# Rescheduling the splits of weight units into high and low parts across the slots of ScalarE and VectorE

A Trainium2 kernel in raw Bass, reviewed for correctness before it was run.

## The reference

~~~python
import jax, jax.numpy as jnp
from jax import lax
import numpy as np
D_MODEL = 1024
BATCH = 1
SEQ = 512
DEPTH = 1
ATT_HEADS = 8
ATT_HEAD_DIM = 64
ATT_WIDTH = ATT_HEADS * ATT_HEAD_DIM
ROPE_FRACTION_DIV = 4
ATT_ROPE_DIM = ATT_HEAD_DIM // ROPE_FRACTION_DIV
ROPE_THETA = 500000.0
IDX_HEADS = 4
IDX_DIM = 64
IDX_ROPE_DIM = IDX_DIM // ROPE_FRACTION_DIV
TOPK_MAX = 256
Q_BLOCK = 128
RET_HEADS = 4
RET_QK_DIM = 64
RET_V_DIM = 128
RET_QK_WIDTH = RET_HEADS * RET_QK_DIM
RET_V_WIDTH = RET_HEADS * RET_V_DIM
RET_CHUNK = 128
RET_THETA = 10000.0
MIX_WIDTH = ATT_WIDTH + RET_V_WIDTH
SPLITS = (ATT_WIDTH, ATT_WIDTH, ATT_WIDTH, ATT_WIDTH,
          IDX_HEADS * IDX_DIM, IDX_DIM, IDX_HEADS,
          RET_QK_WIDTH, RET_QK_WIDTH, RET_V_WIDTH, RET_V_WIDTH)
IN_WIDTH = 4 * ATT_WIDTH + IDX_HEADS * IDX_DIM + IDX_DIM + IDX_HEADS + 2 * RET_QK_WIDTH + 2 * RET_V_WIDTH
EPS = 1e-6
kernel_name = "hymba_dsa_retention_gated_layer"
def rms_norm(x, g):
    xf = x.astype(jnp.float32)
    y = xf * lax.rsqrt(jnp.mean(xf * xf, axis=-1, keepdims=True) + EPS)
    return (y * g.astype(jnp.float32)).astype(x.dtype)
def rotary(x, pos, rot_dim, theta):
    half = rot_dim // 2
    inv = 1.0 / (theta ** (jnp.arange(half, dtype=jnp.float32) / half))
    ang = pos.astype(jnp.float32)[:, None] * inv[None, :]
    cos = jnp.cos(ang)[:, None, :]
    sin = jnp.sin(ang)[:, None, :]
    xr = x[..., :rot_dim].astype(jnp.float32)
    x1, x2 = xr[..., :half], xr[..., half:]
    rot = jnp.concatenate([x1 * cos - x2 * sin, x2 * cos + x1 * sin], axis=-1).astype(x.dtype)
    return jnp.concatenate([rot, x[..., rot_dim:]], axis=-1)
def dsa_attention(q, k, v, q_idx, k_idx, w_idx, topk):
    B, S, H, hd = q.shape
    n_blocks = S // Q_BLOCK
    s_pos = jnp.arange(S)
    k_idx_f = k_idx.astype(jnp.float32)
    def block(i):
        start = i * Q_BLOCK
        qb = lax.dynamic_slice_in_dim(q, start, Q_BLOCK, axis=1)
        qib = lax.dynamic_slice_in_dim(q_idx, start, Q_BLOCK, axis=1)
        wb = lax.dynamic_slice_in_dim(w_idx, start, Q_BLOCK, axis=1)
        t = start + jnp.arange(Q_BLOCK)
        logits = jnp.einsum('bqhd,bsd->bqhs', qib.astype(jnp.float32), k_idx_f) * (IDX_DIM ** -0.5)
        score = jnp.einsum('bqh,bqhs->bqs', wb.astype(jnp.float32) * (IDX_HEADS ** -0.5),
                           jax.nn.relu(logits))
        causal = s_pos[None, :] <= t[:, None]
        score = jnp.where(causal[None], score, -jnp.inf)
        _, sel = lax.top_k(score, topk)
        valid = sel <= t[None, :, None]
        kg = jax.vmap(lambda kb, ib: kb[ib])(k, sel)
        vg = jax.vmap(lambda vb, ib: vb[ib])(v, sel)
        att = jnp.einsum('bqhd,bqkhd->bhqk', qb.astype(jnp.float32),
                         kg.astype(jnp.float32)) * (hd ** -0.5)
        att = jnp.where(valid[:, None], att, -jnp.inf)
        p = jax.nn.softmax(att, axis=-1)
        out = jnp.einsum('bhqk,bqkhd->bqhd', p, vg.astype(jnp.float32))
        return out.astype(q.dtype)
    outs = lax.map(block, jnp.arange(n_blocks))
    return outs.transpose(1, 0, 2, 3, 4).reshape(B, S, H, hd)
def retention(q, k, v):
    B, S, H, dk = q.shape
    dv = v.shape[-1]
    C = RET_CHUNK
    N = S // C
    gamma = 1.0 - 2.0 ** (-5.0 - jnp.arange(H, dtype=jnp.float32))
    log_g = jnp.log(gamma)
    qf = q.astype(jnp.float32).reshape(B, N, C, H, dk)
    kf = (k.astype(jnp.float32) * (dk ** -0.5)).reshape(B, N, C, H, dk)
    vf = v.astype(jnp.float32).reshape(B, N, C, H, dv)
    idx = jnp.arange(C, dtype=jnp.float32)
    diff = idx[:, None] - idx[None, :]
    decay = jnp.where(diff[None] >= 0,
                      jnp.exp(log_g[:, None, None] * jnp.maximum(diff, 0.0)[None]), 0.0)
    scores = jnp.einsum('bnihd,bnjhd->bnhij', qf, kf) * decay[None, None]
    inner = jnp.einsum('bnhij,bnjhe->bnihe', scores, vf)
    zeta = jnp.exp(log_g[:, None] * (C - 1.0 - idx)[None, :])
    kv = jnp.einsum('bnjhd,hj,bnjhe->bnhde', kf, zeta, vf)
    g_chunk = jnp.exp(log_g * C)[None, :, None, None]
    def step(state, kv_n):
        return state * g_chunk + kv_n, state
    _, r_prev = lax.scan(step, jnp.zeros((B, H, dk, dv), jnp.float32), kv.transpose(1, 0, 2, 3, 4))
    r_prev = r_prev.transpose(1, 0, 2, 3, 4)
    xi = jnp.exp(log_g[:, None] * (idx + 1.0)[None, :])
    cross = jnp.einsum('bnihd,hi,bnhde->bnihe', qf, xi, r_prev)
    out = (inner + cross).reshape(B, S, H, dv)
    out = out * lax.rsqrt(jnp.mean(out * out, axis=-1, keepdims=True) + EPS)
    return out.astype(q.dtype)
def setup_inputs(seed: int = 0) -> dict:
    key = jax.random.key(seed)
    kx, kg, kin, kout, kf = jax.random.split(key, 5)
    x = jax.random.normal(kx, (BATCH, SEQ, D_MODEL), jnp.float32)
    norm_gain = 1.0 + 0.02 * jax.random.normal(kg, (DEPTH, D_MODEL), jnp.float32)
    w_in = jax.random.normal(kin, (DEPTH, D_MODEL, IN_WIDTH), jnp.float32) * (D_MODEL ** -0.5)
    w_out = jax.random.normal(kout, (DEPTH, MIX_WIDTH, D_MODEL), jnp.float32) * (MIX_WIDTH ** -0.5)
    final_gain = 1.0 + 0.02 * jax.random.normal(kf, (D_MODEL,), jnp.float32)
    return {"x": x, "norm_gain": norm_gain, "w_in": w_in, "w_out": w_out, "final_gain": final_gain}
def reference(x, norm_gain, w_in, w_out, final_gain):
    B, S, _ = x.shape
    pos = jnp.arange(S)
    topk = min(TOPK_MAX, S // 4)
    split_points = np.cumsum(SPLITS)[:-1].tolist()
    h = x
    for layer in range(DEPTH):
        u = rms_norm(h, norm_gain[layer])
        z = jnp.einsum('bsd,de->bse', u, w_in[layer])
        (q_a, k_a, v_a, g_a, q_i, k_i, w_i, q_r, k_r, v_r, g_r) = jnp.split(z, split_points, axis=-1)
        q_a = rotary(q_a.reshape(B, S, ATT_HEADS, ATT_HEAD_DIM), pos, ATT_ROPE_DIM, ROPE_THETA)
        k_a = rotary(k_a.reshape(B, S, ATT_HEADS, ATT_HEAD_DIM), pos, ATT_ROPE_DIM, ROPE_THETA)
        v_a = v_a.reshape(B, S, ATT_HEADS, ATT_HEAD_DIM)
        q_i = rotary(q_i.reshape(B, S, IDX_HEADS, IDX_DIM), pos, IDX_ROPE_DIM, ROPE_THETA)
        k_i = rotary(k_i.reshape(B, S, 1, IDX_DIM), pos, IDX_ROPE_DIM, ROPE_THETA)[:, :, 0, :]
        y_a = dsa_attention(q_a, k_a, v_a, q_i, k_i, w_i, topk).reshape(B, S, ATT_WIDTH)
        y_a = y_a * jax.nn.silu(g_a)
        q_r = rotary(q_r.reshape(B, S, RET_HEADS, RET_QK_DIM), pos, RET_QK_DIM, RET_THETA)
        k_r = rotary(k_r.reshape(B, S, RET_HEADS, RET_QK_DIM), pos, RET_QK_DIM, RET_THETA)
        v_r = v_r.reshape(B, S, RET_HEADS, RET_V_DIM)
        y_r = retention(q_r, k_r, v_r).reshape(B, S, RET_V_WIDTH)
        y_r = y_r * jax.nn.silu(g_r)
        mix = jnp.concatenate([y_a, y_r], axis=-1)
        h = h + jnp.einsum('bse,ed->bsd', mix, w_out[layer])
    return rms_norm(h, final_gain)
_drawn_inputs = setup_inputs
def setup_inputs(seed=0):
    import zlib
    import numpy as np
    out = dict(_drawn_inputs(seed))
    spreads = {}
    factors = {'norm_gain': 2.987, 'final_gain': 2.874}
    for name, (base, spread) in spreads.items():
        noise = np.random.default_rng([zlib.crc32(name.encode()), seed]).standard_normal(out[name].shape)
        drawn = base * np.exp(spread * noise) if base else spread * noise
        out[name] = __import__('jax').numpy.asarray(drawn.astype(out[name].dtype))
    for name, factor in factors.items():
        out[name] = (out[name] * factor).astype(out[name].dtype)
    return out
~~~

## The kernel before

This version passed the check below.

Parts that the change does not touch are left out, as marked.

~~~python
from contextlib import ExitStack
import numpy as np
import concourse.bass as bass
from concourse import mybir
F32 = mybir.dt.float32
F32R = mybir.dt.float32r
ALU = mybir.AluOpType
ACT = mybir.ActivationFunctionType
P = 128
SEQ, D_MODEL = 512, 1024
MT = SEQ // P
KT = D_MODEL // P
HEADS, HD = 8, 64
ATT_W = HEADS * HD
IDX_HEADS, IDX_DIM = 4, 64
ROPE_HALF = HD // 4 // 2
ROPE_THETA = 500000.0
TOPK = min(256, SEQ // 4)
RH, RQK, RV = 4, 64, 128
RET_THETA = 10000.0
RET_HALF = RQK // 2
EPS = 1e-6
MASKED = -1e30
TAKEN = -3e38
NEVER = -2e38
IDX_W = IDX_HEADS * IDX_DIM + IDX_DIM + IDX_HEADS
BASE = 4 * ATT_W
CHUNKS = [("idx", BASE, IDX_W), ("q", 0, ATT_W), ("k", ATT_W, ATT_W), ("v", 2 * ATT_W, ATT_W),
          ("ret_qk", BASE + IDX_W, 2 * RH * RQK),
          ("ret_v", BASE + IDX_W + 2 * RH * RQK, RH * RV),
          ("ret_gate", BASE + IDX_W + 2 * RH * RQK + RH * RV, RH * RV),
          ("att_gate", 3 * ATT_W, ATT_W)]
NCH = len(CHUNKS)
CW = 512
OUT_CH = D_MODEL // CW
KH = KT // 2
KQ = 2
QS = KT // KQ
UNITS = QS * (NCH + OUT_CH)
RAW, RING = 3, 6
GROUPS = NCH * MT
OUT_GROUPS = OUT_CH * MT
C_V, C_RQK, C_RV, C_RG, C_AG = 3, 4, 5, 6, 7
ATT0 = MT * C_RQK
PAIRS = HEADS // 2
STEPS = MT * PAIRS
RET0 = MT * C_RG
TOPK0 = 5
ROUNDS = TOPK // 8
WARM_UP = 7
TAB = {}
_at = 0
for _n, _w in (("att_cos", MT * ROPE_HALF), ("att_sin", MT * 2 * ROPE_HALF),
               ("ret_cos", MT * RET_HALF), ("ret_sin", MT * 2 * RET_HALF), ("decay", RH * P),
               ("xi", 2 * P), ("zeta", RH), ("g_chunk", 2), ("causal", P)):
    TAB[_n] = (_at, _at + _w)
    _at += _w
TAB_W = _at
def tables():
    t = np.zeros((P, TAB_W), np.float32)
    def put(name, a):
        lo, hi = TAB[name]
        t[:, lo:hi] = np.asarray(a, np.float32).reshape(P, hi - lo)
    def rope(half, theta):
        inv = np.float32(1.0) / (np.float32(theta) ** (np.arange(half, dtype=np.float32) / np.float32(half)))
        ang = (np.arange(SEQ, dtype=np.float32)[:, None] * inv[None, :]).astype(np.float32).astype(np.float64)
        c = np.cos(ang).reshape(MT, P, half).transpose(1, 0, 2)
        s = np.sin(ang).reshape(MT, P, half).transpose(1, 0, 2)
        return c, np.stack([-s, s], axis=2)
    c, s = rope(ROPE_HALF, ROPE_THETA)
    put("att_cos", c), put("att_sin", s)
    c, s = rope(RET_HALF, RET_THETA)
    put("ret_cos", c), put("ret_sin", s)
    log_g = np.log((1.0 - 2.0 ** (-5.0 - np.arange(RH))).astype(np.float32)).astype(np.float64)
    i = np.arange(P, dtype=np.float64)
    diff = i[None, :] - i[:, None]
    decay = np.where(diff[None] >= 0, np.exp(log_g[:, None, None] * np.maximum(diff, 0)), 0.0)
    put("decay", decay.transpose(1, 0, 2) * RQK ** -0.5)
    xi = np.exp(log_g[:, None] * (i + 1.0)[None, :])
    put("xi", np.repeat(xi.reshape(2, 2, P), RQK, axis=1).transpose(1, 0, 2))
    put("zeta", (np.exp(log_g[:, None] * (P - 1.0 - i)[None, :]) * RQK ** -0.5).T)
    put("g_chunk", np.repeat(np.exp(log_g * P).reshape(2, 2), RQK, axis=1).T)
    put("causal", np.where(i[None, :] <= i[:, None], 0.0, MASKED))
    return t
def unit_source(u, w_in, w_out):
    c = u // QS
    if c < NCH:
        _, c0, w = CHUNKS[c]
        src = w_in[0]
    else:
        c0, w, src = CW * (c - NCH), CW, w_out[0]
    k0 = KQ * (u % QS)
    return src[k0 * P:(k0 + KQ) * P, c0:c0 + w].rearrange("(k p) c -> p k c", p=P), w
def splits_at(slot):
    u = QS * (slot // MT + 1)
    return [x for x in {0: [u], 1: [u + 1], 3: [u + 2, u + 3]}.get(slot % MT, []) if x < UNITS]
def steps_before_mix(m):
    return min(STEPS, GROUPS - 2 + m - ATT0)
def block_split_at(slot):
    if slot == ATT0 - 3:
        return 0
    s = slot + 1 - ATT0
    return s // PAIRS if 0 < s < STEPS and s % PAIRS == 0 else None
def rounds_at(slot):
    done = 0
    for g in range(TOPK0, slot + 1):
        n = min(4 if g <= 8 else 3 if g <= 12 else 2, ROUNDS * (MT - 1) - done)
        done += n
    return range(done - n, done) if slot >= TOPK0 else range(0)
def transposed(g):
    c = g // MT
    if g < 0 or g >= GROUPS or c not in (0, 1, 2, C_RQK):
        return None
    return g if c < 3 else g - MT
def hymba_layer(nc, x, norm_gain, w_in, w_out, final_gain, table, out):
    with ExitStack() as ctx:
        def sb(name, shape, dt=F32):
            return ctx.enter_context(nc.sbuf_tensor(name, shape, dt))
        def sem(name):
            return ctx.enter_context(nc.semaphore(name))
        tab = sb("tab", [P, TAB_W])
        ident_t = sb("ident_t", [P, P])
        ident = ident_t[:, :]
        xT_hi = sb("xT_hi", [P, KT, SEQ], F32R)
        xT_lo = sb("xT_lo", [P, KT, SEQ], F32R)
        w_raw = sb("w_raw", [P, RAW, KQ * CW])
        w_hi = sb("w_hi", [P, RING, KQ * CW], F32R)
        w_lo = sb("w_lo", [P, RING, KQ * CW], F32R)
        with nc.sbuf_tensor("k_stack", [P, HEADS, SEQ], F32R) as k_stack:
            pass
        x_h = sb("x_h", [P, MT, D_MODEL])
        x_in, h_out = x_h, x_h
        qT = sb("qT", [P, PAIRS, SEQ])
        q_hl = sb("q_hl", [P, HEADS, P], F32R)
        q_lh = sb("q_lh", [P, HEADS, P], F32R)
        with nc.sbuf_tensor("idx_stack", [P, IDX_HEADS + 2, SEQ], F32R) as idx_stack:
            idx_q, idx_kh, idx_kl = idx_stack[:, 0:IDX_HEADS, :], idx_stack[:, IDX_HEADS, :], idx_stack[:, IDX_HEADS + 1, :]
        retT = sb("retT", [P, 6, SEQ])
        qrT, krT, qxT = retT[:, 0:2, :], retT[:, 2:4, :], retT[:, 4:6, :]
        v_att = sb("v_att", [P, MT, ATT_W])
        v_ret = sb("v_ret", [P, MT, RH * RV])
        kz = sb("kz", [P, MT, RH * RQK])
        zt = sb("zt", [P, 2, CW])
        w_idx = sb("w_idx", [P, MT, IDX_HEADS])
        keys = [None] + [sb(f"keys{b}", [P, (b + 1) * P]) for b in range(1, MT)]
        top8 = sb("top8", [P, 8])
        work = sb("work", [P, 4, SEQ])
        prob = work[:, 0:2, :]
        probT = work[:, 2:4, :]
        mix = sb("mix", [P, MT, 2 * ATT_W])
        th = sb("th", [P, CW])
        tmp = sb("tmp", [P, CW])
        rope_a, rope_b = th, tmp
        junk = sb("junk", [P, CW])
        st_sb = sb("st_sb", [P, RH * P])
        state = zt[:, :, :].rearrange("p n (a e) -> p n a e", a=2)
        small = sb("small", [P, 128])
        gain_rows = st_sb[0:KT, 0:P]
        gain = small[:, 0:8]
        ssq, rstd, half_rstd = small[:, 8:12], small[:, 12:16], small[:, 16:20]
        row_max = small[:, 20:22]
        neg_max = small[:, 22:24]
        den = small[:, 24:40].rearrange("p (b h) -> p b h", b=2)
        rden, acoef = small[:, 40:48], small[:, 48:56]
        ret_ms, ret_r, rcoef = small[:, 56:60], small[:, 60:64], small[:, 64:68]
        out_ms, out_ms1, out_rstd = small[:, 68:76], small[:, 76:80], small[:, 80:84]
        minus_half, ms_eps = small[:, 84:88], small[:, 88:92]
        x_again = retT[:, 0:4, :]
        fgain = retT[:, 4:6, :].rearrange("p a c -> p (a c)")
        bank = [ctx.enter_context(nc.psum_tensor(f"bank{i}", [P, 512], F32)) for i in range(8)]
        proj_ps, score_ps, trans_ps, att_ps, mid_ps = bank[0:2], bank[2:4], bank[4:6], bank[6], bank[7]
        idx_ps = bank[2:6]
        warm_up_zero, x0_left, tab_in, x_loaded, gain_in = sem("warm_up_zero"), sem("x0_left"), sem("tab_in"), [sem(f"x_in{m}") for m in range(MT)], sem("gain_in")
        raw_in = [sem(f"raw_in{i}") for i in range(RAW)]
        again_in, fgain_in, stored = [sem(f"again_in{i}") for i in range(4)], sem("fgain_in"), sem("stored")
        ident_zero, ident_done = sem("ident_zero"), sem("ident_done")
# ... lines 177 to 190 left out
        def T(name):
            lo, hi = TAB[name]
            return tab[:, lo:hi]
        def x_part(m):
            return KQ if m == 0 else KH
        def x_parts(m, k):
            return (0 if m == 0 else KT // KQ + 2 * (m - 1)) + k // x_part(m) + 1
        def x_ps(m, k):
            b = {0: 2, 1: 6, 2: 2, 3: 4}[m] + k // x_part(m)
            return bank[b][:, (k % x_part(m)) * P:(k % x_part(m) + 1) * P]
        block = ctx.enter_context(nc.Block())
        def cols(b):
            return (b + 1) * P
        @block.sync
        def _(sp):
# ... lines 206 to 209 left out
            sp.dma_start(x_in[:, 0, CW:], x[0, 0:P, CW:]).then_inc(x_loaded[0], 16)
            for u in range(UNITS):
                src, w = unit_source(u, w_in, w_out)
                if u >= RAW:
# ... lines 214 to 216 left out
                if u == 1:
                    load_x(1)
                if u == QS - 1:
                    load_x(2)
                    load_x(3)
# ... lines 222 to 238 left out
        def _(pe):
            pe.wait_ge(warm_up_zero, 1)
            for i in range(WARM_UP):
                pe.matmul(proj_ps[0][:, 0:P], th[:, 0:P], th[:, 0:P], start=True, stop=True)
            pe.wait_ge(ident_done, 1)
            pe.wait_ge(gain_in, 16)
            pe.transpose(mid_ps[:, 0:KT], gain_rows, ident[0:KT, 0:KT]).then_inc(gain_t, 1)
            def transpose_x(m):
                pe.wait_ge(x_loaded[m] if m else x0_left, 16)
                for k in range(KT):
                    if m == 0 and k == KH:
                        pe.wait_ge(x_loaded[0], 16)
                    if k == 0 and m == 1:
                        pe.wait_ge(gain_ok, 1)
                    if k == 0 and m >= 2:
                        pe.wait_ge(xlo_done, KT)
                    mm = pe.transpose(x_ps(m, k), x_in[:, m, k * P:(k + 1) * P], ident)
# ... lines 256 to 258 left out
            def proj(g, q):
                c, m = g // MT, g % MT
                u, w = QS * c + q, CHUNKS[c][2] if c < NCH else CW
                if q == 0:
                    if 2 <= g < MT * C_RG + 2:
# ... lines 264 to 278 left out
                for kk in range(KQ):
                    k = KQ * q + kk
                    xh, xl = (t[:, k, m * P:(m + 1) * P] for t in (xT_hi, xT_lo))
                    first, last = k == 0, k == KT - 1
                    pe.matmul(o, xh, hi[:, kk, 0:w], start=first, stop=False)
                    pe.matmul(o, xh, lo[:, kk, 0:w], start=False, stop=False)
                    mm = pe.matmul(o, xl, hi[:, kk, 0:w], start=False, stop=last)
                if q == QS - 1:
                    mm.then_inc(proj_done, 1)
                elif m == MT - 1:
                    mm.then_inc(w_used, 1)
            def transpose_group(g):
                i = transposed(g)
                if i is None:
                    return
                pe.wait_ge(rope_done, i + 1)
                if i == 0:
# ... lines 296 to 304 left out
            def index_logits(b):
                pe.wait_ge(idx_lo_done, b + 1)
                for h in range(IDX_HEADS):
# ... lines 308 to 312 left out
                    q, o = idx_q[:, h, b * P:(b + 1) * P], idx_ps[h][:, 0:cols(b)]
                    pe.matmul(o, q, idx_kh[:, 0:cols(b)], start=True, stop=False)
                    pe.matmul(o, q, idx_kl[:, 0:cols(b)], start=False, stop=True).then_inc(idx_mm, 1)
            def values(s):
                b, p = s // PAIRS, s % PAIRS
                if p == 0 and b >= 1:
                    pe.wait_ge(y_att_psum, b)
                for hh in range(2):
# ... lines 321 to 338 left out
            def scores(s):
# ... lines 340 to 342 left out
                for hh in range(2):
# ... lines 344 to 347 left out
                    h, o = 2 * p + hh, score_ps[hh][:, 0:cols(b)]
                    pe.matmul(o, q_hl[:, h, :], k_stack[:, h, 0:cols(b)], start=True, stop=False)
                    pe.matmul(o, q_lh[:, h, :], k_stack[:, h, 0:cols(b)], start=False, stop=True).then_inc(qk_done, 1)
            def ret_scores(n, hh):
                r = slice(64 * hh, 64 * hh + 64)
# ... lines 353 to 358 left out
                for h in (hh, hh + 2):
                    mm = pe.matmul(mid_ps[:, h * P:(h + 1) * P], krT[r, h // 2, n * P:(n + 1) * P],
                                   qrT[r, h // 2, n * P:(n + 1) * P], start=True, stop=True)
                mm.then_inc(st_mm, 1)
            def ret_kv(n):
                pe.wait_ge(st_evac, n + 1)
                for h in range(RH):
                    r = 64 * (h % 2)
                    mm = pe.matmul(mid_ps[r:r + 64, (h // 2) * RV:(h // 2 + 1) * RV],
                                   kz[:, n, h * RQK:(h + 1) * RQK], v_ret[:, n, h * RV:(h + 1) * RV],
                                   start=True, stop=True)
                mm.then_inc(kv_mm, 1)
            def ret_out(n):
                pe.wait_ge(st_evac, n + 1)
                pe.wait_ge(state_step, RH * min(n + 1, MT - 1))
                for p in range(2):
                    if n:
                        pe.matmul(mid_ps[:, 2 * p * RV:2 * (p + 1) * RV], qxT[:, p, n * P:(n + 1) * P],
                                  state[:, (n - 1) % 2, p, :], start=True, stop=False)
                    for h in (2 * p, 2 * p + 1):
                        mm = pe.matmul(mid_ps[:, h * RV:(h + 1) * RV], st_sb[:, h * P:(h + 1) * P],
# ... lines 380 to 392 left out
            for g in range(GROUPS + OUT_GROUPS):
                proj(g, 0)
                proj(g, 1)
                if g == 0:
                    transpose_x(1)
                if g >= RET0 + 1 and (g - RET0) % 2 == 1 and (g - RET0) // 2 < MT - 1:
                    ret_kv((g - RET0) // 2)
                if 0 <= g - (GROUPS - 1) < MT:
# ... lines 401 to 410 left out
                if 0 <= g - ATT0 - 2 < STEPS:
                    values(g - ATT0 - 2)
                if retention and (g - RET0) % 2 == 0:
                    ret_scores((g - RET0) // 2, 0)
                if 0 <= g - ATT0 - 1 < STEPS:
                    transpose_probs(g - ATT0 - 1)
                if retention and (g - RET0) % 2 == 0:
                    ret_scores((g - RET0) // 2, 1)
                if 0 <= g - ATT0 < STEPS:
                    scores(g - ATT0)
                if retention and (g - RET0) % 2:
                    n = (g - RET0) // 2
                    if n == 1:
# ... lines 424 to 426 left out
        def _(act):
            def split_hi(u):
                w = unit_source(u, w_in, w_out)[1]
                act.wait_ge(raw_in[u % RAW], 16 * (u // RAW + 1))
                if u >= RING:
                    c, q = (u - RING) // QS, (u - RING) % QS
                    if q == QS - 1:
                        act.wait_ge(proj_done, MT * (c + 1))
                    else:
                        act.wait_ge(w_used, (QS - 1) * c + q + 1)
                s, d = (t.rearrange("p (k c) -> p k c", k=KQ)[:, :, 0:w] for t in (w_raw[:, u % RAW, :], w_hi[:, u % RING, :]))
                act.activation(d, s, ACT.Copy).then_inc(whi_done, 1)
# ... lines 439 to 451 left out
            act.wait_ge(gain_ok, 1)
            for u in range(QS):
                x_hi(0, range(KQ * u, KQ * (u + 1)))
                split_hi(u)
            x_hi(1)
            square_x(0)
# ... lines 458 to 481 left out
                        act.wait_ge(rgate_done, i)
                    else:
                        act.wait_ge(rope_done, 4 * MT)
                    act.activation(th[:, :], src[:, :], ACT.Tanh, scale=half_rstd[:, m:m + 1]).then_inc(tanh_done, 1)
            def transposed_out(g):
                i = transposed(g)
                if i is None:
                    return
                c, m = g // MT, g % MT
                t = slice(m * P, (m + 1) * P)
                act.wait_ge(t_done, i + 1)
                if c == 0:
                    for hh in range(2):
                        act.activation(idx_q[0:64, hh::2, t], mid_ps[64 * hh:64 * hh + 64, 0:2 * P].rearrange(
                            "p (a t) -> p a t", a=2), ACT.Copy)
                    act.activation(idx_kh[:, t], mid_ps[:, 2 * P:3 * P], ACT.Copy).then_inc(t_evac, 1)
                    return
                if c == 2:
                    if i == 2 * MT:
                        act.wait_ge(xt_done, x_parts(MT - 1, KT - 1))
                        act.wait_ge(sq_odd, 2)
                    for hh in range(2):
                        ins = act.activation(k_stack[0:64, hh::2, t], mid_ps[64 * hh:64 * hh + 64, :].rearrange(
                            "p (a t) -> p a t", a=PAIRS), ACT.Copy)
                    ins.then_inc(t_evac, 1)
                    return
                if i == 3 * MT:
                    act.wait_ge(idx_mm, IDX_HEADS * (MT - 1))
                src = mid_ps[:, :].rearrange("p (a t) -> p a t", a=4)
                dst = {1: qT, C_RQK: retT[:, 0:4, :]}[c][:, :, t]
                act.activation(dst, src, ACT.Copy).then_inc(t_evac, 1)
            def relus(b):
                for h in range(IDX_HEADS):
                    n = IDX_HEADS * (b - 1) + h
                    act.wait_ge(idx_mm, n + 1)
                    if b >= 2:
                        act.wait_ge(score_step, 5 * (b - 2) + h + 1)
                    act.activation(work[:, h, 0:cols(b)], idx_ps[h][:, 0:cols(b)], ACT.Relu).then_inc(relu_done, 1)
            def block_q_hi(b):
                if b:
                    act.wait_ge(qk_done, HEADS * b)
                for dst, r in ((q_hl, 0), (q_lh, 64)):
                    for hh in range(2):
                        ins = act.activation(dst[r:r + 64, hh::2, :], qT[64 * hh:64 * hh + 64, :, b * P:(b + 1) * P], ACT.Copy)
                ins.then_inc(q_hi_done, 1)
            def exps(s):
                b, p = s // PAIRS, s % PAIRS
                act.wait_ge(negmax_done, s + 1)
                if p == 0 and b >= 2:
                    act.wait_ge(y_att_psum, b - 1)
                for hh in range(2):
                    pr = prob[:, hh, 0:cols(b)]
                    act.activation(pr, pr, ACT.Exp, bias=neg_max[:, hh:hh + 1], scale=HD ** -0.5,
                                   accum_out=den[:, b % 2, 2 * p + hh:2 * p + hh + 1]).then_inc(exp_done, 1)
            def probT_out(s):
                b = s // PAIRS
                for hh in range(2):
                    act.wait_ge(pt_done, 2 * s + hh + 1)
                    if s >= 1:
                        act.wait_ge(pv_done, s)
                    elif hh == 0:
                        act.wait_ge(score_step, 5 * (MT - 1))
                    act.activation(probT[:, hh, 0:cols(b)], trans_ps[hh][:, 0:cols(b)], ACT.Copy).then_inc(pt_evac, 1)
            def ret_squares(n):
                act.wait_ge(ret_mm, n + 1)
                if n == 0:
                    act.wait_ge(warmed, 1)
                for h in range(RH):
                    if h == 0 and n:
                        act.wait_ge(ret_step, 3 * n)
                        act.wait_ge(ret_sq, RH * n)
                    act.activation(junk[:, h * RV:(h + 1) * RV], mid_ps[:, h * RV:(h + 1) * RV], ACT.Square, scale=RV ** -0.5,
                                   accum_out=ret_ms[:, h:h + 1]).then_inc(ret_sq, 1)
            def mix_hi(m):
                act.wait_ge(proj_done, GROUPS - MT + m + 1)
                for half in range(2):
                    act.wait_ge(mixT_mm, 2 * m + half + 1)
                    act.activation(xT_hi[:, KH * half:KH * (half + 1), m * P:(m + 1) * P],
                                   trans_ps[half][:, :].rearrange("p (k t) -> p k t", k=KH), ACT.Copy).then_inc(mixhi_done, 1)
            for g in range(GROUPS + OUT_GROUPS):
                if g:
                    for u in splits_at(g):
                        split_hi(u)
                if 0 <= g - (GROUPS - 1) < MT:
                    mix_hi(g - (GROUPS - 1))
                transposed_out(g - 2)
                if g < GROUPS:
                    project_out(g)
                if g == 0:
                    x_hi(3)
                    split_hi(QS)
                if MT <= g < 2 * MT - 1:
                    relus(g - MT + 1)
                if 0 <= g - ATT0 - 1 < STEPS:
                    probT_out(g - ATT0 - 1)
                if 0 <= g - ATT0 < STEPS:
                    exps(g - ATT0)
                if RET0 <= g < RET0 + 2 * MT and (g - RET0) % 2 == 1:
                    ret_squares((g - RET0) // 2)
                if block_split_at(g) is not None:
                    block_q_hi(block_split_at(g))
                if g >= GROUPS:
                    i = g - GROUPS
                    act.wait_ge(h_added, i + 1)
                    if i:
                        act.wait_ge(h_sq, i)
                    else:
                        act.wait_ge(ret_sq, RH * MT)
                    act.activation(junk[:, :], x_again[:, i % 4, :], ACT.Square,
                                   scale=D_MODEL ** -0.5, accum_out=out_ms[:, i:i + 1]).then_inc(h_sq, 1)
                    if i >= MT:
                        m = i - MT
                        right = h_out[:, m, CW:2 * CW]
                        act.wait_ge(h_gained, i + 1)
                        act.wait_ge(h_step, 2 * m + 2)
                        act.activation(right, right, ACT.Copy, scale=out_rstd[:, m:m + 1]).then_inc(right_ready, 1)
        @block.gpsimd
        def _(pool):
            step = 0
            def xi_times_q(m):
                t = slice(m * P, (m + 1) * P)
                pool.wait_ge(t_evac, 3 * MT + m + 1)
                pool.tensor_tensor(qxT[:, :, t], qrT[:, :, t], T("xi").rearrange("p (a t) -> p a t", a=2),
                                   ALU.mult).then_inc(qx_done, 1)
            def chain(ins):
                nonlocal step
                step += 1
                ins.then_inc(rope_step, 1)
                return step
            def rsqrt(out, ms, eps_at, done, count, more=None):
                n = ms.shape[1]
                if more is None:
                    pool.tensor_scalar(eps_at, ms, EPS, None, ALU.add).then_inc(done, 1)
                else:
                    pool.tensor_scalar(eps_at, ms, more, EPS, ALU.add, ALU.add).then_inc(done, 1)
                pool.wait_ge(done, count + 1)
                pool.tensor_tensor(out, eps_at, minus_half[:, 0:n], ALU.pow).then_inc(done, 1)
                pool.wait_ge(done, count + 2)
            pool.memset(ident, 0.0).then_inc(ident_zero, 1)
            pool.wait_ge(ident_zero, 1)
            pool.affine_select(out=ident, in_=ident, compare_op=ALU.not_equal, fill=1.0, base=0,
                               pattern=[[-1, P]], channel_multiplier=1).then_inc(ident_done, 1)
            pool.memset(minus_half, -0.5).then_inc(minus_half_done, 1)
            pool.wait_ge(minus_half_done, 1)
            def x_rstd(m):
                pool.wait_ge(sq_odd if m % 2 else sq_even, m // 2 + 1)
                c = slice(m, m + 1)
                rsqrt(rstd[:, c], ssq[:, c], ms_eps[:, c], rstd_done, 2 * m)
                pool.tensor_scalar(half_rstd[:, c], rstd[:, c], 0.5, None, ALU.mult).then_inc(hrstd_done, 1)
            for g in range(GROUPS):
                i = transposed(g)
                if i is None:
                    continue
                c, m = g // MT, g % MT
                if c == 0:
                    x_rstd(m)
                ret = c == C_RQK
                heads = 5 if c == 0 else 8
                half = RET_HALF if ret else ROPE_HALF
                z4 = zt[:, g % 2, 0:heads * HD].rearrange("p (h d) -> p h d", h=heads)
                z = z4[:, :, 0:2 * half].rearrange("p h (s e) -> p h s e", s=2)
                ta = rope_a[:, 0:heads * 2 * half].rearrange("p (h s e) -> p h s e", h=heads, s=2)
                tb = rope_b[:, 0:heads * 2 * half].rearrange("p (h s e) -> p h s e", h=heads, s=2)
                cos = T("ret_cos" if ret else "att_cos")[:, m * half:(m + 1) * half]
                sin = T("ret_sin" if ret else "att_sin")[:, 2 * m * half:2 * (m + 1) * half]
                cos = cos.rearrange("p (h e) -> p h e", h=1).broadcast_to([P, heads, half])
                sin = sin.rearrange("p (h s e) -> p h s e", h=1, s=2)
                pool.wait_ge(tab_in, 16)
                zg = g + 1
                pool.wait_ge(z_done, zg)
                pool.wait_ge(rope_done, i) if i else None
# ... lines 653 to 686 left out
        def _(dve):
            def split_lo(u):
                w = unit_source(u, w_in, w_out)[1]
                dve.wait_ge(whi_done, u + 1)
# ... lines 691 to 704 left out
            def square_x(m):
                dve.wait_ge(x_loaded[m], 16)
                dve.tensor_tensor_reduce(out=mix[:, m, :], in0=x_in[:, m, :], in1=x_in[:, m, :], scale=1.0 / D_MODEL,
                                         scalar=0.0, op0=ALU.mult, op1=ALU.add, accum_out=ssq[:, m:m + 1]).then_inc(sq_odd, 1)
            for u in range(QS):
                x_lo(0, range(KQ * u, KQ * (u + 1)))
                split_lo(u)
            x_lo(1)
            square_x(1)
# ... lines 714 to 783 left out
            def gate(g):
# ... lines 785 to 788 left out
                straight = ret or m == MT - 1
                if not straight and tmp_read[0]:
                    dve.wait_ge(*tmp_read[0])
                dst = mix[:, m, w] if straight else tmp[:, :]
# ... lines 793 to 800 left out
                dve.wait_ge(pv_done, PAIRS * (b + 1))
                dve.wait_ge(exp_done, 2 * PAIRS * (b + 1))
                if b:
                    dve.wait_ge(y_att_psum, b)
                dve.reciprocal(rden, den[:, b % 2, :]).then_inc(att_step, 1)
                dve.wait_ge(att_step, 2 * b + 1)
                dve.tensor_scalar(acoef, rden, half_rstd[:, b:b + 1], None, ALU.mult).then_inc(att_step, 1)
                dve.wait_ge(att_step, 2 * b + 2)
                co = acoef.rearrange("p (h d) -> p h d", d=1).broadcast_to([P, HEADS, HD])
                src = att_ps[:, :].rearrange("p (h d) -> p h d", h=HEADS)
                half = mix[:, b, 0:ATT_W]
                if b < MT - 1:
                    dve.tensor_tensor(half.rearrange("p (h d) -> p h d", h=HEADS), src, co, ALU.mult).then_inc(y_att_psum, 1)
                else:
                    dve.wait_ge(*tmp_read[0])
                    dve.tensor_tensor(tmp[:, :].rearrange("p (h d) -> p h d", h=HEADS), src, co, ALU.mult).then_inc(y_att_psum, 1)
                    dve.wait_ge(y_att_psum, b + 1)
                    dve.wait_ge(agate_psum, MT)
                    dve.tensor_tensor(half, half, tmp[:, :], ALU.mult).then_inc(att_mixed, 1)
                    tmp_read[0] = (att_mixed, MT)
            def decayed(n):
                dve.wait_ge(st_mm, 2 * n + 2)
                if n:
                    dve.wait_ge(ret_mm, n)
                dve.tensor_tensor(st_sb[:, :], mid_ps[:, :], T("decay"), ALU.mult).then_inc(st_evac, 1)
            def next_state(n):
                dve.wait_ge(kv_mm, n + 1)
                if n:
                    dve.wait_ge(state_step, RH * n)
                else:
                    dve.wait_ge(state_zeroed, 1)
                if n >= 2:
                    dve.wait_ge(ret_mm, n)
                for h in range(RH):
                    p, hh = h // 2, h % 2
                    r, w = slice(64 * hh, 64 * hh + 64), slice(hh * RV, (hh + 1) * RV)
                    kv = mid_ps[r, p * RV:(p + 1) * RV]
                    if n == 0:
                        ins = dve.tensor_copy(state[r, 0, p, w], kv)
                    else:
                        ins = dve.scalar_tensor_tensor(out=state[r, n % 2, p, w], in0=state[r, (n - 1) % 2, p, w],
                                                       scalar=T("g_chunk")[r, p:p + 1], in1=kv,
                                                       op0=ALU.mult, op1=ALU.add)
                    ins.then_inc(state_step, 1)
            def retention_out(n):
                dve.wait_ge(ret_step, 3 * n + 3)
                if tmp_read[0]:
                    dve.wait_ge(*tmp_read[0])
                dve.tensor_tensor(tmp[:, :].rearrange("p (h d) -> p h d", h=RH),
                                  mid_ps[:, :].rearrange("p (h d) -> p h d", h=RH),
                                  rcoef.rearrange("p (h d) -> p h d", d=1).broadcast_to([P, RH, RV]),
                                  ALU.mult).then_inc(y_ret_psum, 1)
                dve.wait_ge(y_ret_psum, n + 1)
                dve.wait_ge(rgate_done, n + 1)
                half = mix[:, n, ATT_W:2 * ATT_W]
                dve.tensor_tensor(half, half, tmp[:, :], ALU.mult).then_inc(ret_mixed, 1)
                tmp_read[0] = (ret_mixed, n + 1)
            def mix_lo(m):
                for half in range(2):
                    dve.wait_ge(mixhi_done, 2 * m + half + 1)
                    ks, t = slice(KH * half, KH * (half + 1)), slice(m * P, (m + 1) * P)
                    dve.tensor_tensor(xT_lo[:, ks, t], trans_ps[half][:, :].rearrange("p (k t) -> p k t", k=KH),
                                      xT_hi[:, ks, t].bitcast(F32), ALU.subtract).then_inc(mixlo_done, 1)
            def add_residual(i):
                n, m = i // MT, i % MT
                w = slice(n * CW, (n + 1) * CW)
                h = x_again[:, i % 4, :]
                dve.wait_ge(proj_done, GROUPS + i + 1)
                dve.wait_ge(again_in[i % 4], 16 * (i // 4 + 1))
                dve.tensor_tensor(h, proj_ps[i % 2][:, :], h, ALU.add).then_inc(h_added, 1)
                dve.wait_ge(h_added, i + 1)
                dve.wait_ge(fgain_in, 16)
                if i == 0:
                    dve.wait_ge(qk_done, 2 * STEPS)
                dve.tensor_tensor(h_out[:, m, w], h, fgain[:, w], ALU.mult).then_inc(h_gained, 1)
            def normalise(m):
                dve.wait_ge(h_step, 2 * m + 2)
                w = slice(0, CW)
                dve.tensor_scalar(h_out[:, m, w], h_out[:, m, w], out_rstd[:, m:m + 1], None, ALU.mult).then_inc(left_ready, 1)
            for g in range(GROUPS + OUT_GROUPS):
                for u in splits_at(g):
                    split_lo(u)
                if 0 <= g - 2 < MT:
                    index_lo(g - 2)
                if 0 <= g - 2 - 2 * MT < MT:
                    key_lo(g - 2 - 2 * MT)
                if g >= RET0 + 1 and (g - RET0) % 2 == 1 and (g - RET0) // 2 < MT - 1:
                    next_state((g - RET0) // 2)
                if 0 <= g - (GROUPS - 1) < MT:
                    mix_lo(g - (GROUPS - 1))
                if MT * C_RG <= g < GROUPS:
                    gate(g)
                if g >= GROUPS:
                    add_residual(g - GROUPS)
                    if g >= GROUPS + MT:
                        normalise(g - GROUPS - MT)
                if MT <= g < 2 * MT - 1:
                    index_scores(g - MT + 1)
                s = g - ATT0 - 2
                if 0 <= s < STEPS and s % PAIRS == PAIRS - 1:
                    attention_out(s // PAIRS)
                if RET0 <= g < RET0 + 2 * MT and (g - RET0) % 2 == 0:
                    decayed((g - RET0) // 2)
                if 0 <= g - ATT0 < STEPS:
                    masked_max(g - ATT0)
                if RET0 <= g < RET0 + 2 * MT and (g - RET0) % 2 == 1:
                    retention_out((g - RET0) // 2)
                if block_split_at(g) is not None:
                    block_q_lo(block_split_at(g))
                for r in rounds_at(g):
                    topk_round(r)
    return nc
_INS = ["x", "norm_gain", "w_in", "w_out", "final_gain"]
def kernel(**inputs):
    import concourse.bacc as bacc
    from concourse.bass_utils import run_bass_kernel_spmd
    nc = bacc.Bacc("TRN2", target_bir_lowering=False, num_devices=1)
    arrays = {n: np.ascontiguousarray(inputs[n]) for n in _INS}
    arrays["table"] = tables()
    args = [nc.dram_tensor(f"in_{n}", a.shape, mybir.dt.from_np(a.dtype), kind="ExternalInput").ap()
            for n, a in arrays.items()]
    out = nc.dram_tensor("out", (1, SEQ, D_MODEL), F32, kind="ExternalOutput").ap()
    hymba_layer(nc, *args, out)
    r = run_bass_kernel_spmd(nc, [{f"in_{n}": a for n, a in arrays.items()}], core_ids=[0])
    return r.results[0]["out"]
~~~

## The change

Each chunk of weights comes in four units that ScalarE rounds to a high part and VectorE turns into a low part, one chunk ahead of TensorE. The change moves the first two units of the next chunk to slots 1 and 2 of the current chunk and places them after `project_out` on ScalarE and after all but `topk_round` on VectorE. The last two units, whose ring places free up only in slot 3, are marked urgent and stay at the start of that slot. The aim is to keep evacuations, masking and attention off the back of splits that have slack.

~~~diff
--- before.py
+++ after.py
@@ -90,11 +90,12 @@
     else:
         c0, w, src = CW * (c - NCH), CW, w_out[0]
     k0 = KQ * (u % QS)
     return src[k0 * P:(k0 + KQ) * P, c0:c0 + w].rearrange("(k p) c -> p k c", p=P), w
-def splits_at(slot):
+def splits_at(slot, urgent):
     u = QS * (slot // MT + 1)
-    return [x for x in {0: [u], 1: [u + 1], 3: [u + 2, u + 3]}.get(slot % MT, []) if x < UNITS]
+    units = {1: [u], 2: [u + 1], 3: [u + 2, u + 3]}.get(slot % MT, [])
+    return [x for x in units if x < UNITS and urgent == (x % QS >= QS - 2)]
 def steps_before_mix(m):
     return min(STEPS, GROUPS - 2 + m - ATT0)
 def block_split_at(slot):
     if slot == ATT0 - 3:
@@ -558,19 +559,19 @@
                     act.wait_ge(mixT_mm, 2 * m + half + 1)
                     act.activation(xT_hi[:, KH * half:KH * (half + 1), m * P:(m + 1) * P],
                                    trans_ps[half][:, :].rearrange("p (k t) -> p k t", k=KH), ACT.Copy).then_inc(mixhi_done, 1)
             for g in range(GROUPS + OUT_GROUPS):
-                if g:
-                    for u in splits_at(g):
-                        split_hi(u)
+                for u in splits_at(g, urgent=True):
+                    split_hi(u)
                 if 0 <= g - (GROUPS - 1) < MT:
                     mix_hi(g - (GROUPS - 1))
                 transposed_out(g - 2)
                 if g < GROUPS:
                     project_out(g)
+                for u in splits_at(g, urgent=False):
+                    split_hi(u)
                 if g == 0:
                     x_hi(3)
-                    split_hi(QS)
                 if MT <= g < 2 * MT - 1:
                     relus(g - MT + 1)
                 if 0 <= g - ATT0 - 1 < STEPS:
                     probT_out(g - ATT0 - 1)
@@ -877,9 +878,9 @@
                 dve.wait_ge(h_step, 2 * m + 2)
                 w = slice(0, CW)
                 dve.tensor_scalar(h_out[:, m, w], h_out[:, m, w], out_rstd[:, m:m + 1], None, ALU.mult).then_inc(left_ready, 1)
             for g in range(GROUPS + OUT_GROUPS):
-                for u in splits_at(g):
+                for u in splits_at(g, urgent=True):
                     split_lo(u)
                 if 0 <= g - 2 < MT:
                     index_lo(g - 2)
                 if 0 <= g - 2 - 2 * MT < MT:
@@ -906,8 +907,10 @@
                 if RET0 <= g < RET0 + 2 * MT and (g - RET0) % 2 == 1:
                     retention_out((g - RET0) // 2)
                 if block_split_at(g) is not None:
                     block_q_lo(block_split_at(g))
+                for u in splits_at(g, urgent=False):
+                    split_lo(u)
                 for r in rounds_at(g):
                     topk_round(r)
     return nc
 _INS = ["x", "norm_gain", "w_in", "w_out", "final_gain"]
~~~

## The check

The check is the build for the chip, then a run in the instruction-level simulator with its race detector on. The run must end, and the outputs must be finite and agree with the reference within bounds. The ways it can end:

A. it passes
B. a data race: two accesses to the same memory (SBUF, PSUM or DRAM) that nothing orders, a PSUM bank conflict among them
C. a semaphore race: a wait that different increments can meet, or an increment or clear that is not ordered with a wait and can change what the wait sees
D. deadlock or hang: instructions wait on each other for ever, whether the build finds the cycle, the simulator stops, or the run times out
E. NaN or inf turns up in an output or on the way
F. wrong values: finite, but they differ from the reference by more than the check allows
G. a read of memory that was never written or still holds another tile's data, or an access out of bounds
H. the build refuses the kernel: no space, an operand or instruction that the hardware rules do not allow, or a check of the builder such as low-precision accumulation
I. the chip stops the program with an error

## The review, before the run

Numbers: QS = 4, RAW = 3, RING = 6, UNITS = 40, GROUPS = 32. Units 0 to 3 are split in the prologue. For chunk c+1 with u = 4(c+1), the old slots were 4c, 4c+1, 4c+3, 4c+3. The new ones are 4c+1 (late), 4c+2 (late), 4c+3, 4c+3 (early).

**Coverage and order.** `urgent == (x % QS >= QS - 2)` selects u+2 and u+3 only, and both lie in slot 3. Each unit from 4 to 39 appears once per engine in ascending order. So `whi_done` still counts units, and `dve.wait_ge(whi_done, u + 1)` means the right one. Removing `split_hi(QS)` at g == 0 is matched by unit 4 at slot 1. Safe.

**w_hi / w_lo ring.** Unit u replaces u-6. Units u and u+1 replace quarters 2 and 3 of chunk c-1, free before slot 4c. Units u+2 and u+3 wait on `w_used` 3c+1 and 3c+2, which TensorE gives in `proj(4c+3, 0)` and `proj(4c+3, 1)` at the head of its slot, as before. VectorE's write of `w_lo` is ordered through `whi_done`. No new race.

**w_raw.** A load of unit u must wait until unit u-3 is split on both engines. Inside the main body this holds: u+3 is needed in slot 4c+3 and depends on split u in slot 4c+1. The first splits (4 in slot 1, 5 in slot 2) release the loads of units 7 and 8 in time.

**ScalarE against VectorE inside a slot.** `split_hi` now follows `project_out(g)`, which needs `proj(g)` and earlier gates. None of that needs VectorE's late `split_lo` of the same slot. `exps(g - ATT0)` needs `masked_max`, which precedes the late `split_lo`. Relus in slots 5 and 6 wait on `score_step` of earlier slots. No cycle.

**PSUM and values.** The splits touch no PSUM and compute the same numbers. Visible accesses keep their own waits, so nothing seen depended on the moved `whi_done` wait.

**Output phase: least trust.** Unit 36 was split at the start of slot 32, before `add_residual(0)`. It is now split late in slot 33, after `add_residual(0)` and `add_residual(1)`. The sync engine cannot issue the load of unit 39 into raw place 0 until unit 36 has left it.

Meanwhile `add_residual(0)` waits on `again_in[0]` and then `fgain_in`. Those DMAs fill `x_again` and `fgain`, which share `retT` with the retention operands, so they can start only near slots 30 and 31. By then sync is at units 36 to 39. The Trainium skill (DMA: Bandwidth & Descriptors) says a DMA's semaphore wait is taken by the issuing sequencer before dispatch. A blocked load of unit 39 therefore holds back every sync DMA written after it.

If the reload of x or of the final gain is issued after `for u in range(UNITS)`, the cycle is:
- sync waits for `split_lo(36)`;
- `split_lo(36)` is behind `add_residual(0)` in VectorE's order;
- `add_residual(0)` waits for `again_in[0]` or `fgain_in`, which sync has not issued.

The old schedule had no such cycle, because `split_lo(36)` came first in slot 32. The sync tail is left out, so its placement cannot be closed by a line. ScalarE's visible loop issues no such DMA, which makes sync the natural home. If these loads precede unit 39, or come from GpSimd, the change is safe. Second-round reloads (i = 4 to 7) after unit 39 are harmless, since unit 36 gets split once the first two residuals pass.

**Build.** Both visible callers pass `urgent=`. Shapes and allocations are unchanged.

Chances: A 0.37, B 0.04, C 0.01, D 0.53, E 0.01, F 0.02, G 0.01, H 0.01, I 0.00

Forecast: D

## The result

The version deadlocked.

~~~text
DeadlockException: Deadlock detected!
simulate(): machine quiescent with 8 timeline(s) still parked — deadlock:
  core 0 I-135: parked on SemWait { wait: SyncWait { sync_type: semaphore, id: 131, ant_name: Some("wlo_done"), wait_mode: sem_ge_imm, wait_value: Some(37), wait_reg: None }, receive_overhead_ns: 0 }
  core 0 I-1877: parked on SemWait { wait: SyncWait { sync_type: semaphore, id: 176, ant_name: Some("h_added"), wait_mode: sem_ge_imm, wait_value: Some(1), wait_reg: None }, receive_overhead_ns: 12 }
  core 0 I-2647: parked on SemWait { wait: SyncWait { sync_type: semaphore, id: 176, ant_name: Some("h_added"), wait_mode: sem_ge_imm, wait_value: Some(1), wait_reg: None }, receive_overhead_ns: 4 }
  core 0 I-2938: parked on SemWait { wait: SyncWait { sync_type: semaphore, id: 178, ant_name: Some("h_sq"), wait_mode: sem_ge_imm, wait_value: Some(5), wait_reg: None }, receive_overhead_ns: 35 }
  core 0 I-2940: parked on DeviceAcquire { device: Engine { engine: Pool, component: WAIT_STAGE }, role: OTHER, parts: DeviceParts { mask: 65535, mode: 0 } }
  core 0 I-2942: parked on DeviceAcquire { device: Engine { engine: Pool, component: WAIT_STAGE }, role: OTHER, parts: DeviceParts { mask: 65535, mode: 0 } }
  core 0 I-3720: parked on SemWait { wait: SyncWait { sync_type: semaphore, id: 111, ant_name: Some("again_in0"), wait_mode: sem_ge_imm, wait_value: Some(16), wait_reg: None }, receive_overhead_ns: 7 }
  core 0 I-3723: parked on DeviceAcquire { device: Engine { engine: DVE, component: WAIT_STAGE }, role: OTHER, parts: DeviceParts { mask: 65535, mode: 0 } }
  Core 0: SP waits for DVE, DVE waits for SP.
  Core 0: SP is stuck at I-135 (DMACopy, kernel.py:217): wlo_done (Sem131) is 36 and must be >= 37. DVE I-3748 (TensorTensor, kernel.py:694) would add 1, but comes 16 instructions after I-3720, where DVE is stuck; 3 more instructions would add to it.
  Core 0: DVE is stuck at I-3720 (TensorTensor, kernel.py:871): again_in0 (Sem111) is 0 and must be >= 16. SP I-137 (DMACopy, kernel.py:225) would add 16, but comes 1 instruction after I-135, where SP is stuck; 1 more instruction would add to it.
  Core 0: PL is stuck at I-2938 (TensorScalarPtr, kernel.py:617): h_sq (Sem178) is 0 and must be >= 5. ACT I-2648 (Activation, kernel.py:591) would add 1, but comes 1 instruction after I-2647, where ACT is stuck; 7 more instructions would add to it.
  Core 0: ACT is stuck at I-2647 (EventSemaphore, just before kernel.py:591): h_added (Sem176) is 0 and must be >= 1. DVE I-3720 (TensorTensor, kernel.py:871) would add 1, but DVE is stuck at it; 7 more instructions would add to it.
[cut]
~~~

## The repair

A later version passed the same check. Against the failing version:

~~~diff
--- before.py
+++ after.py
@@ -85,22 +85,22 @@
 def unit_source(u, w_in, w_out):
     c = u // QS
     if c < NCH:
         _, c0, w = CHUNKS[c]
         src = w_in[0]
     else:
         c0, w, src = CW * (c - NCH), CW, w_out[0]
     k0 = KQ * (u % QS)
     return src[k0 * P:(k0 + KQ) * P, c0:c0 + w].rearrange("(k p) c -> p k c", p=P), w
-def splits_at(slot, urgent):
+def splits_at(slot):
     u = QS * (slot // MT + 1)
-    units = {1: [u], 2: [u + 1], 3: [u + 2, u + 3]}.get(slot % MT, [])
-    return [x for x in units if x < UNITS and urgent == (x % QS >= QS - 2)]
+    beside = {1: [u], 2: [u + 1], 3: [u + 2, u + 3]} if slot < MT else {0: [u], 1: [u + 1], 3: [u + 2, u + 3]}
+    return [x for x in beside.get(slot % MT, []) if x < UNITS]
 def steps_before_mix(m):
     return min(STEPS, GROUPS - 2 + m - ATT0)
 def block_split_at(slot):
     if slot == ATT0 - 3:
         return 0
     s = slot + 1 - ATT0
     return s // PAIRS if 0 < s < STEPS and s % PAIRS == 0 else None
 def rounds_at(slot):
     done = 0
@@ -554,26 +554,26 @@
                     act.activation(junk[:, h * RV:(h + 1) * RV], mid_ps[:, h * RV:(h + 1) * RV], ACT.Square, scale=RV ** -0.5,
                                    accum_out=ret_ms[:, h:h + 1]).then_inc(ret_sq, 1)
             def mix_hi(m):
                 act.wait_ge(proj_done, GROUPS - MT + m + 1)
                 for half in range(2):
                     act.wait_ge(mixT_mm, 2 * m + half + 1)
                     act.activation(xT_hi[:, KH * half:KH * (half + 1), m * P:(m + 1) * P],
                                    trans_ps[half][:, :].rearrange("p (k t) -> p k t", k=KH), ACT.Copy).then_inc(mixhi_done, 1)
             for g in range(GROUPS + OUT_GROUPS):
-                for u in splits_at(g, urgent=True):
+                for u in splits_at(g) if g >= MT - 1 else []:
                     split_hi(u)
                 if 0 <= g - (GROUPS - 1) < MT:
                     mix_hi(g - (GROUPS - 1))
                 transposed_out(g - 2)
                 if g < GROUPS:
                     project_out(g)
-                for u in splits_at(g, urgent=False):
+                for u in splits_at(g) if g < MT - 1 else []:
                     split_hi(u)
                 if g == 0:
                     x_hi(3)
                 if MT <= g < 2 * MT - 1:
                     relus(g - MT + 1)
                 if 0 <= g - ATT0 - 1 < STEPS:
                     probT_out(g - ATT0 - 1)
                 if 0 <= g - ATT0 < STEPS:
                     exps(g - ATT0)
@@ -873,19 +873,19 @@
                 dve.wait_ge(fgain_in, 16)
                 if i == 0:
                     dve.wait_ge(qk_done, 2 * STEPS)
                 dve.tensor_tensor(h_out[:, m, w], h, fgain[:, w], ALU.mult).then_inc(h_gained, 1)
             def normalise(m):
                 dve.wait_ge(h_step, 2 * m + 2)
                 w = slice(0, CW)
                 dve.tensor_scalar(h_out[:, m, w], h_out[:, m, w], out_rstd[:, m:m + 1], None, ALU.mult).then_inc(left_ready, 1)
             for g in range(GROUPS + OUT_GROUPS):
-                for u in splits_at(g, urgent=True):
+                for u in splits_at(g) if g >= MT - 1 else []:
                     split_lo(u)
                 if 0 <= g - 2 < MT:
                     index_lo(g - 2)
                 if 0 <= g - 2 - 2 * MT < MT:
                     key_lo(g - 2 - 2 * MT)
                 if g >= RET0 + 1 and (g - RET0) % 2 == 1 and (g - RET0) // 2 < MT - 1:
                     next_state((g - RET0) // 2)
                 if 0 <= g - (GROUPS - 1) < MT:
                     mix_lo(g - (GROUPS - 1))
@@ -902,19 +902,19 @@
                     attention_out(s // PAIRS)
                 if RET0 <= g < RET0 + 2 * MT and (g - RET0) % 2 == 0:
                     decayed((g - RET0) // 2)
                 if 0 <= g - ATT0 < STEPS:
                     masked_max(g - ATT0)
                 if RET0 <= g < RET0 + 2 * MT and (g - RET0) % 2 == 1:
                     retention_out((g - RET0) // 2)
                 if block_split_at(g) is not None:
                     block_q_lo(block_split_at(g))
-                for u in splits_at(g, urgent=False):
+                for u in splits_at(g) if g < MT - 1 else []:
                     split_lo(u)
                 for r in rounds_at(g):
                     topk_round(r)
     return nc
 _INS = ["x", "norm_gain", "w_in", "w_out", "final_gain"]
 def kernel(**inputs):
     import concourse.bacc as bacc
     from concourse.bass_utils import run_bass_kernel_spmd
     nc = bacc.Bacc("TRN2", target_bir_lowering=False, num_devices=1)
~~~

## Why

**The lines.** The new `units = {1: [u], 2: [u + 1], 3: [u + 2, u + 3]}.get(slot % MT, [])` moves the first unit of a chunk from slot 0 to slot 1. `urgent == (x % QS >= QS - 2)` then sends it to the late loops in both engine bodies. For chunk 9 (u = 4·(32//4 + 1) = 36), unit 36 leaves the head of slot 32 and goes late into slot 33.

**Code order on VectorE.** Slot 32 holds `add_residual(0)`, with `dve.wait_ge(again_in[i % 4], 16 * (i // 4 + 1))`, which is `again_in0` ≥ 16. Only after it, late in slot 33, comes `split_lo(36)`. The tool agrees: I-3748, which would raise `wlo_done`, "comes 16 instructions after I-3720, where DVE is stuck".

**Code order on sync.** I-135 waits for `wlo_done` ≥ 37. The wait's own line is left out above. The number fits the load of unit 39: RAW = 3, so 39 shares raw place 0 with unit 36 and needs units 0 to 36 split, a count of 37. I-137, which would raise `again_in0`, comes after it.

**The cycle.**
- Units 0 to 35 are split, so `wlo_done` is 36.
- Sync waits at the load of unit 39 for VectorE's `split_lo(36)`.
- VectorE waits at `add_residual(0)` for the reload of x, which sync has not reached.

"SP waits for DVE, DVE waits for SP."

**A second path.** On ScalarE, slot 32 ends with `act.wait_ge(h_added, i + 1)`, i = 0, and the late `split_hi(36)` of slot 33 comes after it. `split_lo(36)` needs `dve.wait_ge(whi_done, u + 1)`. So even with `split_lo(36)` moved ahead on VectorE, it would wait for ScalarE, ScalarE for `h_added`, and `h_added` for `add_residual(0)`. By code order, moving VectorE's split alone would still deadlock (not run). Pool's wait for `h_sq` ≥ 5 follows from ScalarE's stop.

**Why the earlier version passed.** `{0: [u], 1: [u + 1], 3: [u + 2, u + 3]}` put unit 36 at the top of slot 32 on both engines. That is before the `h_added` wait and before `add_residual(0)`, so sync could load unit 39 and go on to the reloads.

**The repair.** Two parts act together:
- `else {0: [u], 1: [u + 1], 3: [u + 2, u + 3]}` returns unit 36 to slot 32;
- `for u in splits_at(g) if g >= MT - 1 else []` at the top of both loops places it before that slot's waits.

Either alone would not be enough, by code order (not run): late in slot 32 is still behind `add_residual(0)`, and early in slot 33 is too. Together they remove the cycle itself; they do not silence a check.

The `if slot < MT` branch and the loops with `if g < MT - 1 else []` keep the new placement for units 4 and 5 only. They have no part in the cure. Dropping the name `urgent` is only a change of form, but its test `x % QS >= QS - 2`, which kept unit 36 out of the top loops, had to give way to the one on `g`. Returning the other moved units from 8 on to their old slots is not called for by the message; a smaller repair would put only unit 36 back at the head of slot 32 on both engines (by the code shown, not run).

**Not settled.** The sync lines around kernel.py:217 and 225 are left out, so the reload's other waits cannot be seen. The engine holding I-1877 is not named in the text shown.

## On a chip

It would hang on a chip as well: the engines run separate instruction streams that meet only through semaphores, and here two of them each wait for an increment that stands later in the other's stream. The Trainium skill (Debugging Trainium Hangs) lists an unsatisfiable set of semaphore waits as a cause of kernel hangs; no chip run is shown.

## The review in hindsight

The review was right in letter and in mechanism. The deciding step was to follow the last chunk separately: "Unit 36 was split at the start of slot 32, before `add_residual(0)`. It is now split late in slot 33". Joining that to raw place 0 and unit 39 gave the same cycle between sync and VectorE that the tool printed, with `again_in[0]` as VectorE's wait. It rightly said that the one open premise, where sync issues the reload, lay in lines left out.

There is one real gap. Under "ScalarE against VectorE inside a slot" it concluded "No cycle", which nothing shown contradicts for those two engines alone, after looking at `exps`, `relus` and `project_out`, but not at the output phase of ScalarE's loop. `act.wait_ge(h_added, i + 1)` at the end of slot 32 stands before the late `split_hi(36)` of slot 33, so ScalarE closes the cycle through sync by a second path through `whi_done`. The visible code shows ScalarE's and VectorE's part of this. A reader who took the review's cycle as complete might move only `split_lo(36)` back, and by code order that would still deadlock.

## What to carry to other kernels

When work that frees a buffer is moved later, find every load waiting for that buffer, and then every DMA that the same issuing engine reaches only after that load. If the moved work now stands behind a wait for one of those DMAs, the two engines block each other. Trace the last chunk and the change of phase separately, because a schedule that is sound in the steady state can fail where new waits begin. Repeat the trace on each engine that does a part of the moved work.
